# A change to a kernel

A Trainium2 kernel in Tile. Each change is traced through the code before it is run; then its result is given, and at the end why.

## The inputs

From the reference program:

~~~python
D_MODEL = 1024
BATCH = 1
SEQ = 512
DEPTH = 1
DEC_BATCH = 8
DEC_SEQ = 4
PAST_LEN = 4096
PAGE_SIZE = 128
N_META = 16
D_MIX = D_MODEL
D_MLSTM = D_MIX // 2
D_LRU = D_MIX - D_MLSTM
MLSTM_HEADS = 4
MLSTM_HEAD_DIM = D_MLSTM // MLSTM_HEADS
LRU_BLOCKS = 8
LRU_BLOCK_DIM = D_LRU // LRU_BLOCKS
CONV_WIDTH = 4
LRU_C = 8.0
CHUNK = 64
D_FF = ((8 * D_MODEL // 3 + 127) // 128) * 128
EPS = 1e-6
SPLITS = [D_MLSTM, 2 * D_MLSTM, 3 * D_MLSTM, 4 * D_MLSTM, 4 * D_MLSTM + MLSTM_HEADS,
          4 * D_MLSTM + 2 * MLSTM_HEADS, 4 * D_MLSTM + 2 * MLSTM_HEADS + D_LRU]
D_IN = 4 * D_MLSTM + 2 * MLSTM_HEADS + 2 * D_LRU
kernel_name = "hymba_mlstm_rglru_macaron_step"
~~~

The reference program's inputs, by name, type and shape:

~~~text
x_prompt: float32 [1, 512, 1024]
x_sample: float32 [8, 4, 1024]
state_mlstm_C: float32 [1, 8, 4, 128, 128]
state_mlstm_n: float32 [1, 8, 4, 128]
state_mlstm_m: float32 [1, 8, 4]
state_lru_h: float32 [1, 8, 512]
state_conv: float32 [1, 8, 3, 512]
meta_tokens: float32 [16, 1024]
g_ff1: float32 [1, 1024]
w_ff1_gate: float32 [1, 1024, 2816]
w_ff1_up: float32 [1, 1024, 2816]
w_ff1_down: float32 [1, 2816, 1024]
g_mix: float32 [1, 1024]
w_in: float32 [1, 1024, 3080]
b_gates: float32 [1, 8]
conv_w: float32 [1, 4, 512]
conv_b: float32 [1, 512]
w_rg_a: float32 [1, 8, 64, 64]
b_rg_a: float32 [1, 512]
w_rg_x: float32 [1, 8, 64, 64]
b_rg_x: float32 [1, 512]
lru_lambda: float32 [1, 512]
g_mlstm_out: float32 [1, 512]
g_lru_out: float32 [1, 512]
w_out: float32 [1, 1024, 1024]
g_ff2: float32 [1, 1024]
w_ff2_gate: float32 [1, 1024, 2816]
w_ff2_up: float32 [1, 1024, 2816]
w_ff2_down: float32 [1, 2816, 1024]
g_final: float32 [1024]
~~~

## The kernel

This version passes the check below. Parts that the changes do not touch are left out, as marked.

~~~python
from contextlib import ExitStack
import concourse.bass as bass
import concourse.tile as tile
from concourse import mybir
from concourse._compat import with_exitstack
F32 = mybir.dt.float32
F32R = mybir.dt.float32r
AF = mybir.ActivationFunctionType
ALU = mybir.AluOpType
PSUM = bass.MemoryType.PSUM
P = 128
KD = 8
KF = 22
T = 560
C16 = 16
TQ = T - C16
NP = 528
NB = 8
H = 4
EPS = 1e-6
NEG = -1e30
G1, GM, G2, GF = 0, 8, 16, 24
CW = 32
CB = 48
BA = 52
BX = 56
LAM = 60
GH = 64
GL = 68
CS = 72
H0 = 168
N0 = 200
NCONST = 232
WO = (0, 512, 912, 1184, 1328, 1344)
WTOT = 1376
T0 = (16, 128, 256, 384, 512)
KROWS = (128, 128, 128, 128, 16, 32)
O_HP, O_HS, O_CP, O_CS, O_NP, O_NS = 0, 4, 36, 48, 144, 148
NOUT = 180
@with_exitstack
def hymba_step(ctx, tc, xT, wgu1, wdn1, win, wout, wgu2, wdn2, consts, small, c0t, wrg,
# ... lines 42 to 44 left out
    cst = ctx.enter_context(tc.tile_pool(name="cst", bufs=1))
    xsp = ctx.enter_context(tc.tile_pool(name="xsp", bufs=1))
    wp = ctx.enter_context(tc.tile_pool(name="wp", bufs=3))
    tp = ctx.enter_context(tc.tile_pool(name="tp", bufs=5))
    psm = ctx.enter_context(tc.tile_pool(name="psm", bufs=3, space=PSUM))
    psa = ctx.enter_context(tc.tile_pool(name="psa", bufs=2, space=PSUM))
    chunks = []
    def ff_chunks(wgu, wdn):
        for f in range(KF):
            chunks.append((wgu[f, 0], 1024))
            chunks.append((wgu[f, 1], 1024))
        for d in range(KD):
            for c, n in ((0, 1024), (1024, 1024), (2048, 768)):
                chunks.append((wdn[d, :, c:c + n], n))
# ... lines 59 to 66 left out
    AHEAD = 2
    def w_tiles(i):
        raw = wp.tile([P, 1024], F32, tag="raw", name="raw")
        hi = wp.tile([P, 1024], F32R, tag="hi", name="whi")
        lo = wp.tile([P, 1024], F32R, tag="lo", name="wlo")
        ready[i] = (hi, lo)
        return raw, hi, lo
    def w_part(i, t, c, n):
        raw, hi, lo = t
        nc.sync.dma_start(raw[:, c:c + n], chunks[i][0][:, c:c + n])
        act.copy(hi[:, c:c + n], raw[:, c:c + n])
        dve.tensor_tensor(lo[:, c:c + n], raw[:, c:c + n], hi[:, c:c + n], op=ALU.subtract)
    def prep_to(i):
        while state["emit"] <= min(i, len(chunks) - 1):
            j = state["emit"]
            w_part(j, w_tiles(j), 0, chunks[j][1])
            state["emit"] += 1
    def next_w():
        i = state["use"]
        state["use"] += 1
        prep_to(i + AHEAD)
        return ready.pop(i)
    def split_mm(ps, w, ks, xh, xl, c0, first, last, hfs=(0, 1), wk=None):
        wh, wl = w
        n = (T - c0) // 2
        for j, k in enumerate(ks):
            kk = k if wk is None else wk[j]
            ws = slice(kk * P, (kk + 1) * P)
            for i, (a, b) in enumerate(((wh, xh), (wh, xl), (wl, xh))):
                for hf in hfs:
                    pe.matmul(ps[:, hf, :n], a[:, ws], b[k][:, c0 + hf * n:c0 + hf * n + n],
                              start=first and j == 0 and i == 0,
                              stop=last and j == len(ks) - 1 and i == 2)
    def mm_tile(name="ps"):
        return psm.tile([P, 2, 512], F32, tag="mm", name=name)
    def aux_tile(name="aux"):
        return psa.tile([P, 512], F32, tag="aux", name=name)
    def halves(ap, n):
        return ap.rearrange("p (a b) -> p a b", a=2, b=n)
    X = cst.tile([P, KD, T], F32, name="X")
    C = cst.tile([P, NCONST], F32, name="C")
    sm = cst.tile([H, 10], F32, name="sm")
    eps_c = cst.tile([P, 1], F32, name="eps_c")
    pool.memset(eps_c, EPS)
    one_m = {}
    for n in (1024, 512, 128, 1):
        one_m[n] = cst.tile([P, P], F32, name=f"ones{n}")
        pool.memset(one_m[n], 1.0 / n)
    osm = cst.tile([P, NOUT], F32, name="osm")
    om = cst.tile([H, 9], F32, name="om")
    dum = cst.tile([P, 1], F32, name="dum")
    def new_xs():
        hi = [xsp.tile([P, T], F32R, tag=f"xh{k}", name=f"xh{k}") for k in range(KD)]
        lo = [xsp.tile([P, T], F32R, tag=f"xl{k}", name=f"xl{k}") for k in range(KD)]
        return hi, lo
    def newton(r, v, t, c=0.0):
        dve.scalar_tensor_tensor(t, v, c, r, op0=ALU.add, op1=ALU.mult)
        dve.scalar_tensor_tensor(t, t, -0.5, r, op0=ALU.mult, op1=ALU.mult)
        dve.scalar_tensor_tensor(r, t, 1.5, r, op0=ALU.add, op1=ALU.mult)
    def rsqrt(r, v, t):
        act.activation(r, v, AF.Abs_reciprocal_sqrt, bias=eps_c)
        newton(r, v, t, EPS)
    def tmp(name="tmp"):
        return tp.tile([P, T], F32, tag="t", name=name)
    class Norm:
        def __init__(self, gcol, c0):
            self.g, self.c0 = gcol, c0
            self.acc = cst.tile([P, T], F32, tag="acc", name="acc")
            self.r = cst.tile([P, T], F32, tag="r", name="r")
            self.hi, self.lo = new_xs()
        def split(self, d):
            c0 = self.c0
            x = X[:, d, c0:]
            g = C[:, self.g + d:self.g + d + 1]
            act.activation(self.hi[d][:, c0:], x, AF.Identity, scale=g)
            dve.scalar_tensor_tensor(self.lo[d][:, c0:], x, g, self.hi[d][:, c0:].bitcast(F32),
                                     op0=ALU.mult, op1=ALU.subtract)
        def square(self, d):
            c0 = self.c0
            x = X[:, d, c0:]
            if d == 0:
                act.activation(self.acc[:, c0:], x, AF.Square)
            else:
                s = tmp("sq")
                act.activation(s[:, c0:], x, AF.Square)
                pool.tensor_tensor(self.acc[:, c0:], self.acc[:, c0:], s[:, c0:], op=ALU.add)
        def add(self, d):
            self.split(d)
            self.square(d)
        def finish(self):
            c0 = self.c0
            n = (T - c0) // 2
            t = tmp("rn")
            for hf in range(2):
                o = slice(c0 + hf * n, c0 + hf * n + n)
                ps = aux_tile("psn")
                pe.matmul(ps[:, :n], one_m[1024], self.acc[:, o], start=True, stop=True)
                rsqrt(self.r[:, o], ps[:, :n], t[:, o])
            return self.r
    def ffn_up(nrm, c0, hh, hl, f, pg, pu, r):
        n = (T - c0) // 2
        t, u = tmp("t"), tmp("u")
        tv, uv, rv = t[:, c0:], u[:, c0:], r[:, c0:]
        dve.tensor_tensor(halves(tv, n), pg[:, :, :n], halves(rv, n), op=ALU.mult)
        act.activation(tv, tv, AF.Silu)
        dve.tensor_tensor(halves(uv, n), pu[:, :, :n], halves(rv, n), op=ALU.mult)
        dve.tensor_tensor(uv, uv, tv, op=ALU.mult)
        act.copy(hh[f][:, c0:], uv)
        dve.tensor_tensor(hl[f][:, c0:], uv, hh[f][:, c0:], op=ALU.subtract)
    CK = [(0, 8), (8, 16), (16, 22)]
    def down_mm(ps, w3, hh, hl, c0, hfs=(0, 1), ck=CK):
        for c, (a, b) in enumerate(ck):
            w = next_w() if w3 is None else w3[c]
            split_mm(ps, w, range(a, b), hh, hl, c0, a == 0, b == KF, hfs, range(b - a))
    def h_tiles(hp):
        return ([hp.tile([P, T], F32R, name=f"hh{f}") for f in range(KF)],
                [hp.tile([P, T], F32R, name=f"hl{f}") for f in range(KF)])
    def resid(ps, d, c0, hfs=(0, 1)):
        n = (T - c0) // 2
        xv = halves(X[:, d, c0:], n)[:, hfs[0]:hfs[-1] + 1]
        dve.scalar_tensor_tensor(xv, ps[:, hfs[0]:hfs[-1] + 1, :n], 0.5, xv, op0=ALU.mult, op1=ALU.add)
    n1 = Norm(G1, 0)
    nc.sync.dma_start(X[:, 0, :], xT[0])
    nc.scalar.dma_start(C, consts)
    wt = [w_tiles(i) for i in range(3)]
    state["emit"] = 3
    with tc.tile_pool(name="hp1", bufs=1) as hp:
        hh, hl = h_tiles(hp)
        p3 = [mm_tile("pg"), mm_tile("pu"), mm_tile("pg")]
        have_x, have_w, done = -1, [0, 0, 0], [0, 0, 0]
        for kind, j in (("w", 0), ("x", 0), ("x", 1), ("w", 1), ("x", 2), ("w", 2), ("x", 3), ("w", 0), ("x", 4),
                        ("w", 1), ("x", 5), ("w", 2), ("x", 6), ("x", 7)):
            if kind == "w":
                w_part(j, wt[j], have_w[j] * P, 512)
                have_w[j] += 4
            else:
                if j:
                    nc.sync.dma_start(X[:, j, :], xT[j])
                n1.split(j)
                have_x = j
            for i in range(3):
                ks = range(done[i], min(have_x + 1, have_w[i]))
                if ks:
                    split_mm(p3[i], ready[i], ks, n1.hi, n1.lo, 0, ks[0] == 0, ks[-1] == KD - 1)
                    done[i] = ks[-1] + 1
        nc.scalar.dma_start(sm, small)
        for i in range(3):
            next_w()
        for d in range(KD):
            n1.square(d)
        r = None
        for f in range(KF):
            pg, pu = (p3[0], p3[1]) if f == 0 else (p3[2] if f == 1 else mm_tile("pg"), mm_tile("pu"))
            if f > 1:
                split_mm(pg, next_w(), range(KD), n1.hi, n1.lo, 0, True, True)
            if f > 0:
                split_mm(pu, next_w(), range(KD), n1.hi, n1.lo, 0, True, True)
            else:
                r = n1.finish()
            ffn_up(n1, 0, hh, hl, f, pg, pu, r)
        nm = Norm(GM, 0)
        for d in range(KD):
            ps = mm_tile("pd")
            down_mm(ps, None, hh, hl, 0)
            resid(ps, d, 0)
            nm.add(d)
    n2 = Norm(G2, C16)
    mixer(tc, dict(locals()))
    with tc.tile_pool(name="hp2", bufs=1) as hp:
        hh, hl = h_tiles(hp)
        r = None
        for f in range(KF):
            pg, pu = mm_tile("pg"), mm_tile("pu")
            split_mm(pg, next_w(), range(KD), n2.hi, n2.lo, C16, True, True)
            if r is None:
                r = n2.finish()
            split_mm(pu, next_w(), range(KD), n2.hi, n2.lo, C16, True, True)
            ffn_up(n2, C16, hh, hl, f, pg, pu, r)
        act.activation(dum, eps_c, AF.Abs_reciprocal_sqrt)
        acc = cst.tile([P, T], F32, tag="acc", name="acc")
        rf = cst.tile([P, T], F32, tag="r", name="rf")
        g = [C[:, GF + d:GF + d + 1] for d in range(KD)]
        def out_square(d, hf):
            x, o = X[:, d, C16 + 272 * hf:C16 + 272 * hf + 272], slice(272 * hf, 272 * hf + 272)
            if d == 0:
                act.activation(acc[:, o], x, AF.Square)
            else:
                s = tmp("sq")
                act.activation(s[:, :272], x, AF.Square)
                if d == KD - 1:
                    act.activation(x, x, AF.Identity, scale=g[d])
                    return s
                pool.tensor_tensor(acc[:, o], acc[:, o], s[:, :272], op=ALU.add)
            act.activation(x, x, AF.Identity, scale=g[d])
        for d in range(KD - 2):
            ps = mm_tile("pd")
            down_mm(ps, None, hh, hl, C16)
            resid(ps, d, C16)
            for hf in range(2):
                out_square(d, hf)
# ... lines 267 to 270 left out
        for c, (a, b) in enumerate(CK):
            raw = wp.tile([P, 1024], F32, tag="raw", name="raw")
# ... lines 273 to 283 left out
        for hf in range(2):
# ... lines 285 to 290 left out
            pe.matmul(ps[:, :272], one_m[1024], acc[:, o], start=True, stop=False)
            pe.matmul(ps[:, :272], one_m[1024], last[:, :272], start=False, stop=True)
            rsqrt(rf[:, o], ps[:, :272], tmp("rn")[:, :272])
            for d in range(KD):
                x = X[:, d, C16 + 272 * hf:C16 + 272 * hf + 272]
                eng = pool if d in (2, 5) else dve
                eng.tensor_tensor(x, x, rf[:, o], op=ALU.mult)
            for a, b in ((0, 4), (4, 8)):
                nc.sync.dma_start(y[a:b, :, o].rearrange("d p t -> p d t"),
                                  X[:, a:b, C16 + 272 * hf:C16 + 272 * hf + 272])
@with_exitstack
def mixer(ctx, tc, e):
    nc = tc.nc
    act, dve, pool, pe = nc.scalar, nc.vector, nc.gpsimd, nc.tensor
    C, X, sm, om, osm, one_m = e["C"], e["X"], e["sm"], e["om"], e["osm"], e["one_m"]
    nm, n2 = e["nm"], e["n2"]
    mm_tile, aux_tile, halves = e["mm_tile"], e["aux_tile"], e["halves"]
    next_w, split_mm, newton = e["next_w"], e["split_mm"], e["newton"]
    eps_c = e["eps_c"]
    mp = ctx.enter_context(tc.tile_pool(name="mix", bufs=1))
    dp = ctx.enter_context(tc.tile_pool(name="rows", bufs=1, space=bass.MemoryType.DRAM))
    def slot(name="slot"):
        return mp.tile([P, 592], F32, tag="s", name=name, bufs=24)
    ident = mp.tile([P, P], F32, name="ident")
    pool.memset(ident, 0.0)
    pool.affine_select(out=ident, in_=ident, compare_op=ALU.not_equal, fill=1.0, base=0,
                       pattern=[[-1, P]], channel_multiplier=1)
    cmask = mp.tile([P, P], F32, name="cmask")
    pool.memset(cmask, 0.0)
    pool.affine_select(out=cmask, in_=cmask, compare_op=ALU.is_ge, fill=NEG, base=0,
                       pattern=[[1, P]], channel_multiplier=-1)
    smask = mp.tile([32, NB, 4], F32, name="smask")
    pool.memset(smask, 0.0)
    pool.affine_select(out=smask, in_=smask, compare_op=ALU.is_ge, fill=NEG, base=0,
                       pattern=[[4, NB], [1, 4]], channel_multiplier=-1)
    pool.affine_select(out=smask, in_=smask, compare_op=ALU.is_ge, fill=NEG, base=0,
                       pattern=[[-4, NB], [0, 4]], channel_multiplier=1)
    seqm = mp.tile([96, NB], F32, name="seqm")
    pool.memset(seqm, 1.0)
    for i in range(3):
        sl = seqm[32 * i:32 * i + 32]
        pool.affine_select(out=sl, in_=sl, compare_op=ALU.is_ge, fill=0.0, base=0,
                           pattern=[[-4, NB]], channel_multiplier=1)
        pool.affine_select(out=sl, in_=sl, compare_op=ALU.is_ge, fill=0.0, base=3,
                           pattern=[[4, NB]], channel_multiplier=-1)
    keep = mp.tile([H, T], F32, name="keep")
# ... lines 337 to 340 left out
    lc = mp.tile([P, 8, 4], F32, name="lc")
# ... lines 342 to 351 left out
    gh2 = mp.tile([P, H], F32, name="gh2")
    dve.tensor_scalar(gh2, C[:, GH:GH + 4], 0.5, None, op0=ALU.mult)
    wrg = mp.tile([P, 2, 4, P], F32, name="wrg")
# ... lines 355 to 358 left out
    ps = mm_tile("pgate")
    split_mm(ps, next_w(), range(KD), nm.hi, nm.lo, 0, True, True)
    r = nm.finish()
    def row(name):
        return slot(name)[:H, :T]
# ... lines 364 to 373 left out
    act.activation(t1, t1, AF.Ln, bias=1.0)
    dve.scalar_tensor_tensor(lf, t2, 0.0, t1, op0=ALU.min, op1=ALU.subtract)
    def seq(ap, j):
        return ap[:, NP:T].rearrange("p (b j) -> p b j", j=4)[:, :, j]
# ... lines 378 to 392 left out
    Wi = mp.tile([H, NB, 4], F32, name="Wi")
# ... lines 394 to 396 left out
    rows = dp.tile([3, H, TQ], F32, name="rows")
# ... lines 398 to 403 left out
    def blk3(ap, n):
        return ap.rearrange("p (a b) -> p a b", a=n, b=P)
# ... lines 406 to 416 left out
    ws3 = mp.tile([H, 3, 32], F32, name="ws3")
# ... lines 418 to 421 left out
    PAIR = {(0, 1): 4, (0, 2): 5, (0, 3): 6, (1, 2): 7, (1, 3): 8, (2, 3): 9}
    col = mp.tile([P, 18, H], F32, name="col")
    wm = mp.tile([96, H, NB], F32R, name="wm")
    def columns():
        pc = aux_tile("pcol")
        def to_col(i, src):
            n = src.shape[-1]
            pe.matmul(pc[:n, i * H:i * H + H], src, ident[:H, :H], start=True, stop=True)
        for b in range(4):
            to_col(b, Bc[:, b * P:b * P + P])
            to_col(10 + b, WS[:, b * P:b * P + P])
        to_col(4, R1[:, 0:128])
        to_col(7, R1[:, 128:256])
        to_col(9, R1[:, 256:384])
        to_col(5, R23[:, 0:128])
        to_col(8, R23[:, 128:256])
        to_col(6, R23[:, 256:384])
        to_col(14, Bc[:, 512:NP])
        to_col(15, WS[:, 512:NP])
        to_col(16, Bc[:, NP:T])
        to_col(17, ws3.rearrange("p a b -> p (a b)"))
        flat = col.rearrange("p a h -> p (a h)")
        dve.tensor_copy(flat[:, 0:10 * H], pc[:, 0:10 * H])
        dve.tensor_copy(flat[:16, 14 * H:15 * H], pc[:16, 14 * H:15 * H])
        dve.tensor_copy(flat[:32, 16 * H:17 * H], pc[:32, 16 * H:17 * H])
        act.activation(flat[:, 10 * H:14 * H], pc[:, 10 * H:14 * H], AF.Exp)
        act.activation(flat[:16, 15 * H:16 * H], pc[:16, 15 * H:16 * H], AF.Exp)
        act.activation(flat[:96, 17 * H:18 * H], pc[:96, 17 * H:18 * H], AF.Exp)
        wsp = mp.tile([96, H], F32R, name="wsp")
        dve.tensor_copy(wsp, col[:96, 17, :])
        dve.tensor_tensor(wsp[64:96, :], col[64:96, 17, :], wsp[64:96, :].bitcast(F32), op=ALU.subtract)
        dve.tensor_tensor(wm, wsp.bitcast(F32).unsqueeze(2).to_broadcast([96, H, NB]),
                          seqm.unsqueeze(1).to_broadcast([96, H, NB]), op=ALU.mult)
    def proj(c0):
        ps = mm_tile("pz")
        split_mm(ps, next_w(), range(KD), nm.hi, nm.lo, c0, True, True)
        return ps
    def evac(ps, c0, scale=None, name="z"):
        n = (T - c0) // 2
        o = slot(name)
        ov, rv = halves(o[:, :T - c0], n), halves(r[:, c0:], n)
        if scale is None:
            dve.tensor_tensor(ov, ps[:, :, :n], rv, op=ALU.mult)
        else:
            dve.scalar_tensor_tensor(ov, ps[:, :, :n], scale, rv, op0=ALU.mult, op1=ALU.mult)
        return o
    hlru = [None] * 4
    lacc = mp.tile([P, TQ], F32, name="lacc")
    U = 584
    def smp(ap, j0, j1):
        return ap[:, 531:587].rearrange("p (b j) -> p b j", j=7)[:, :, j0:j1]
    def lru(ct):
        ps = proj(0)
        xp = slot("xp")
        pool.memset(xp[:, 0:3], 0.0)
        pool.tensor_copy(smp(xp, 0, 3),
                         C[:, CS + 24 * ct:CS + 24 * ct + 24].rearrange("p (b j) -> p b j", j=3))
        dve.tensor_tensor(xp[:, 3:283], ps[:, 0, :280], r[:, :280], op=ALU.mult)
        dve.tensor_tensor(xp[:, 283:531], ps[:, 1, :248], r[:, 280:NP], op=ALU.mult)
        dve.tensor_tensor(smp(xp, 3, 7), ps[:, 1, 248:280].rearrange("p (b j) -> p b j", j=4),
                          r[:, NP:T].rearrange("p (b j) -> p b j", j=4), op=ALU.mult)
        pool.tensor_copy(osm[:, O_CP + 3 * ct:O_CP + 3 * ct + 3], xp[:, 528:531])
        pool.tensor_copy(osm[:, O_CS + 24 * ct:O_CS + 24 * ct + 24].rearrange("p (b j) -> p b j", j=3),
                         smp(xp, 4, 7))
        xc = slot("xc")
        w = lambda j: C[:, CW + 4 * ct + j:CW + 4 * ct + j + 1]
        dve.tensor_scalar(xc[:, :U], xp[:, 0:U], w(0), C[:, CB + ct:CB + ct + 1], op0=ALU.mult, op1=ALU.add)
        for j in range(1, 4):
            dve.scalar_tensor_tensor(xc[:, :U], xp[:, j:j + U], w(j), xc[:, :U], op0=ALU.mult, op1=ALU.add)
        yield
        yield
        th = []
        for g, hb in ((0, hba), (1, hbx)):
            pz = mm_tile("prg")
            for hf in range(2):
                pe.matmul(pz[:, hf, :292], wrg[:, g, ct, :], xc[:, hf * 292:hf * 292 + 292], start=True, stop=True)
            t = slot("th")
            act.activation(halves(t[:, :U], 292), pz[:, :, :292], AF.Tanh, bias=hb[:, ct:ct + 1], scale=0.5)
            th.append(t[:, :U])
        tr, ti = th
        a0, tt = slot("a0")[:, :U], slot("tt")[:, :U]
        act.activation(a0, tr, AF.Exp, bias=nsp4[:, ct:ct + 1], scale=nsp4[:, ct:ct + 1])
        act.activation(tt, tr, AF.Tanh, bias=sp2[:, ct:ct + 1], scale=sp2[:, ct:ct + 1])
        act.activation(tr, tt, AF.Sqrt)
        dve.tensor_scalar(a0, a0, 0.5, 0.5, op0=ALU.mult, op1=ALU.add)
        dve.scalar_tensor_tensor(tt, tt, 1.0, a0, op0=ALU.add, op1=ALU.mult)
        dve.scalar_tensor_tensor(a0, tt, 2.0, a0, op0=ALU.subtract, op1=ALU.mult)
        dve.scalar_tensor_tensor(ti, ti, 1.0, xc[:, :U], op0=ALU.add, op1=ALU.mult)
        pool.tensor_tensor(tr, tr, a0, op=ALU.mult)
        dve.scalar_tensor_tensor(ti, ti, -1.0, tr, op0=ALU.mult, op1=ALU.mult)
        dve.tensor_scalar(a0, a0, -2.0, -1.0, op0=ALU.mult, op1=ALU.add)
        def start(ap):
            return ap[:, 528:584].rearrange("p (b j) -> p b j", j=7)[:, :, 2]
        pool.memset(start(a0), 0.0)
        pool.tensor_copy(start(ti), C[:, H0 + 8 * ct:H0 + 8 * ct + 8])
        hs = slot("hs")
        dve.tensor_tensor_scan(hs[:, :U], a0, ti, 0.0, op0=ALU.mult, op1=ALU.add)
        hlru[ct] = hs
        pool.tensor_copy(osm[:, O_HP + ct:O_HP + ct + 1], hs[:, NP - 1:NP])
        pool.tensor_copy(osm[:, O_HS + 8 * ct:O_HS + 8 * ct + 8], smp(hs, 3, 4)[:, :, 0])
        sq = slot("lsq") if ct else lacc
        act.activation(sq[:, :512], hs[:, C16:NP], AF.Square)
        act.activation(sq[:, 512:TQ].rearrange("p (b j) -> p b j", j=4), smp(hs, 0, 4), AF.Square)
        if ct:
            pool.tensor_tensor(lacc, lacc, sq[:, :TQ], op=ALU.add)
    hn = [None] * H
    def head(h):
        c0 = mp.tile([P, NB, P], F32, tag="c0", name="c0", bufs=2)
        nc.scalar.dma_start(c0, e["c0t"][h])
        Ab, Eb = slot("Ab"), slot("Eb")
        Wb = mp.tile([P, NB, 4], F32, tag="Wb", name="Wb", bufs=2)
        nc.sync.dma_start(Ab[:, :TQ], rows[0, h].partition_broadcast(P))
        nc.sync.dma_start(Eb[:, :TQ], rows[1, h].partition_broadcast(P))
        nc.sync.dma_start(Wb.rearrange("p b j -> p (b j)"), rows[2, h, :32].partition_broadcast(P))
        kT = evac(proj(0), 0, 128 ** -0.5, "kT")
        yield
        qT = evac(proj(C16), C16, None, "qT")
        yield
        vT = evac(proj(0), 0, None, "vT")
        if h == 0:
            columns()
        Am = slot("Am")
        pool.tensor_tensor(Am[:, 0:112], Ab[:, 0:112], cmask[:, 16:128], op=ALU.add)
        pool.tensor_tensor(blk3(Am[:, 112:496], 3), blk3(Ab[:, 112:496], 3),
                           cmask.unsqueeze(1).to_broadcast([P, 3, P]), op=ALU.add)
        pool.tensor_copy(Am[:, 496:512], Ab[:, 496:512])
        pool.tensor_tensor(Am[:16, 512:528], Ab[:16, 496:512], cmask[:16, :16], op=ALU.add)
        pool.tensor_tensor(Am[:32, 528:560], Ab[:32, 512:544], smask.rearrange("p b j -> p (b j)"), op=ALU.add)
        W = mp.tile([P, WTOT], F32, tag="W", name="W")
        def wexp(o, n, src, c, rows=P):
            act.activation(W[:rows, o:o + n], src[:rows], AF.Exp, bias=col[:rows, c, h:h + 1])
        for i in range(4):
            for j in range(i, 4):
                a = max(C16, 128 * j)
                b = 128 * (j + 1) if j < 3 else NP
                wexp(WO[i] + a - T0[i], b - a, (Am if i == j else Ab)[:, a - C16:b - C16], i if i == j else PAIR[i, j])
        wexp(WO[4], 16, Am[:, 512:528], 14, 16)
        wexp(WO[5], 32, Am[:, 528:560], 16, 32)
        kv3 = mp.tile([P, 2, 3, 32], F32, tag="kv3", name="kv3", bufs=2)
        pool.tensor_copy(kv3[:, 0], kT[:, NP:T].unsqueeze(1).to_broadcast([P, 3, 32]))
        pool.tensor_copy(kv3[:, 1], vT[:, NP:T].unsqueeze(1).to_broadcast([P, 3, 32]))
        yield
        pA, pB = mm_tile("pA"), aux_tile("pB")
        def score(dst, i):
            ks = kT[:, 128 * i:128 * i + KROWS[i]] if i < 4 else kT[:, 512:NP] if i == 4 else kT[:, NP:T]
            qs = qT[:, T0[i] - C16:512] if i < 5 else qT[:, 512:TQ]
            pe.matmul(dst, ks, qs, start=True, stop=True)
        score(pA[:, 0, :512], 0)
        score(pA[:, 1, :400], 1)
# ... lines 571 to 578 left out
        D = slot("D")
# ... lines 580 to 583 left out
        K = mp.tile([P, 5, P], F32, tag="K", name="K", bufs=1)
        V = mp.tile([P, 5, 132], F32, tag="V", name="V", bufs=2)
        V5 = mp.tile([32, P], F32, tag="V5", name="V5", bufs=2)
        K5s = mp.tile([96, P], F32R, tag="K5s", name="K5s", bufs=2)
        V5s = mp.tile([96, P], F32R, tag="V5s", name="V5s", bufs=2)
        v5w = mp.tile([96, P], F32, tag="v5w", name="v5w", bufs=1)
# ... lines 590 to 606 left out
        Vm = mp.tile([96, NB, P], F32R, tag="Vm", name="Vm")
        dve.tensor_tensor(Vm, V5s.bitcast(F32).unsqueeze(1).to_broadcast([96, NB, P]),
                          seqm.unsqueeze(2).to_broadcast([96, NB, P]), op=ALU.mult)
        yield
        qw = mp.tile([P, NB, 4], F32, tag="qw", name="qw", bufs=2)
        qn = mp.tile([P, NB, 4], F32, tag="qn", name="qn", bufs=2)
        pool.tensor_tensor(qw, qT[:, 512:TQ].rearrange("p (b j) -> p b j", j=4), Wb, op=ALU.mult)
        n0 = C[:, N0 + 8 * h:N0 + 8 * h + 8]
        pool.tensor_tensor(qn, qw, n0.unsqueeze(2).to_broadcast([P, NB, 4]), op=ALU.mult)
        pn, pd = mm_tile("pn"), aux_tile("pden")
        for i in range(5):
            a = T0[i] - C16
            pe.matmul(pn[:, 0, a:512], V[:KROWS[i], i, :P], W[:KROWS[i], WO[i]:WO[i] + 512 - a],
                      start=i == 0, stop=i == 4)
        pe.matmul(pn[:, 1, 0:32], V5, W[:32, WO[5]:WO[5] + 32], start=True, stop=False)
        for b in range(NB):
            pe.matmul(pn[:, 1, 4 * b:4 * b + 4], c0[:, b, :], qw[:, b, :], start=False, stop=b == NB - 1)
        pe.matmul(pd[:, 0:112], one_m[1], W[:, 0:112], start=True, stop=True)
        pe.matmul(pd[:, 112:512], one_m[1], D[:, 112:512], start=True, stop=True)
        pe.matmul(pn[:, 1, 64:96], one_m[1][:32, :], W[:32, WO[5]:WO[5] + 32], start=True, stop=False)
        pe.matmul(pn[:, 1, 64:96], one_m[1], qn.rearrange("p b j -> p (b j)"), start=False, stop=True)
        sq, dd, rs = slot("sq"), slot("dd"), slot("rs")
        act.activation(sq[:, :512], pn[:, 0, :], AF.Square)
        act.activation(sq[:, 512:TQ], pn[:, 1, :32], AF.Square)
        act.activation(dd[:, :512], pd, AF.Square, scale=EPS ** 0.5)
        act.activation(dd[:, 512:TQ], pn[:, 1, 64:96], AF.Square, scale=EPS ** 0.5)
        dve.tensor_tensor(dd[:, :TQ], dd[:, :TQ], Eb[:, :TQ], op=ALU.max)
        dve.tensor_tensor(K[:, 0:4, :], K[:, 0:4, :], col[:, 10:14, h:h + 1].to_broadcast([P, 4, P]), op=ALU.mult)
        dve.tensor_scalar(K[:16, 4, :], K[:16, 4, :], col[:16, 15, h:h + 1], None, op0=ALU.mult)
        yield
        pv = aux_tile("pv")
        pe.matmul(pv, one_m[128], sq[:, 0:512], start=True, stop=True)
        pe.matmul(pn[:, 1, 128:160], one_m[128], sq[:, 512:TQ], start=True, stop=True)
        dve.tensor_tensor(dd[:, :512], pv, dd[:, :512], op=ALU.add)
        dve.tensor_tensor(dd[:, 512:TQ], pn[:, 1, 128:160], dd[:, 512:TQ], op=ALU.add)
        act.activation(rs[:, :TQ], dd[:, :TQ], AF.Abs_reciprocal_sqrt)
        newton(rs[:, :TQ], dd[:, :TQ], slot("nt")[:, :TQ])
        g = gh2[:, h:h + 1]
        o = slot("hn")
        dve.scalar_tensor_tensor(o[:, :512], pn[:, 0, :], g, rs[:, :512], op0=ALU.mult, op1=ALU.mult)
        dve.scalar_tensor_tensor(o[:, 512:TQ], pn[:, 1, :32], g, rs[:, 512:TQ], op0=ALU.mult, op1=ALU.mult)
        hn[h] = o
        yield
        px = mm_tile("px")
        for hf in range(2):
            pe.matmul(px[:, hf, :], K5s, Vm[:, 4 * hf:4 * hf + 4, :].rearrange("p b e -> p (b e)"),
                      start=True, stop=True)
        pool.tensor_tensor(c0, c0, Wb[:, :, 3:4].to_broadcast([P, NB, P]), op=ALU.mult)
        cf = c0.rearrange("p (a b) e -> p a (b e)", a=2)
        dve.tensor_tensor(cf, cf, px, op=ALU.add)
        nc.sync.dma_start(e["o_cs"][h], c0)
        py = aux_tile("py")
        pe.matmul(py[:, 256:264], K5s, wm[:, h, :], start=True, stop=True)
        ns = osm[:, O_NS + 8 * h:O_NS + 8 * h + 8]
        dve.tensor_tensor(ns, n0, Wb[:, :, 3], op=ALU.mult)
        dve.tensor_tensor(ns, ns, py[:, 256:264], op=ALU.add)
        for i in range(5):
            pe.matmul(py[:, 0:129], K[:KROWS[i], i, :], V[:KROWS[i], i, 0:129], start=i == 0, stop=i == 4)
        cp = mp.tile([P, P], F32, tag="cp", name="cp", bufs=2)
        act.copy(cp, py[:, :P])
        dve.tensor_copy(osm[:, O_NP + h:O_NP + h + 1], py[:, P:P + 1])
        nc.sync.dma_start(e["o_cp"][h], cp)
    yg = [None] * 4
    def gate_lru(ct):
        o = evac(proj(C16), C16, None, "yg")
        act.activation(o[:, :TQ], o[:, :TQ], AF.Gelu_apprx_tanh)
        yg[ct] = o
        yield
    mix = [None] * 8
    def norm_lru():
        pl, px = aux_tile("pl"), aux_tile("pl2")
        pe.matmul(pl, one_m[512], lacc[:, :512], start=True, stop=True)
        pe.matmul(px[:, :32], one_m[512], lacc[:, 512:TQ], start=True, stop=True)
        rl, t = slot("rl"), slot("rlt")
        act.activation(rl[:, :512], pl, AF.Abs_reciprocal_sqrt, bias=eps_c)
        act.activation(rl[:, 512:TQ], px[:, :32], AF.Abs_reciprocal_sqrt, bias=eps_c)
        newton(rl[:, :512], pl, t[:, :512], EPS)
        newton(rl[:, 512:TQ], px[:, :32], t[:, 512:TQ], EPS)
        for ct in range(4):
            hs = hlru[ct]
            g = C[:, GL + ct:GL + ct + 1]
            lh = slot("lh")
            dve.scalar_tensor_tensor(lh[:, :512], hs[:, C16:NP], g, rl[:, :512], op0=ALU.mult, op1=ALU.mult)
            dve.scalar_tensor_tensor(lh[:, 512:TQ].rearrange("p (b j) -> p b j", j=4), smp(hs, 0, 4), g,
                                     rl[:, 512:TQ].rearrange("p (b j) -> p b j", j=4), op0=ALU.mult, op1=ALU.mult)
            o = yg[ct]
            dve.tensor_tensor(o[:, :TQ], o[:, :TQ], lh[:, :TQ], op=ALU.mult)
            mix[4 + ct] = o
    def gate_head(h):
        o = evac(proj(C16), C16, None, "o")
        act.activation(o[:, :TQ], o[:, :TQ], AF.Tanh, scale=0.5)
        dve.scalar_tensor_tensor(o[:, :TQ], o[:, :TQ], 1.0, hn[h][:, :TQ], op0=ALU.add, op1=ALU.mult)
        mix[h] = o
        yield
    later = []
    def step(task=None, n=1):
        for i in range(n):
            if task is not None:
                later.append(task)
                next(task, None)
            for t in list(later):
                if t is not task and next(t, later) is later:
                    later.remove(t)
    for h in range(H):
        t = head(h)
        next(t)
        for old in list(later):
            if next(old, later) is later:
                later.remove(old)
        for i in range(2):
            next(t)
            for old in list(later):
                if next(old, later) is later:
                    later.remove(old)
        later.append(t)
        step(lru(h))
    for ct in range(4):
        step(gate_lru(ct))
    while later:
        step()
    nc.sync.dma_start(e["o_small"], osm)
    for h in range(H):
        step(gate_head(h))
        if h == 0:
            norm_lru()
    step()
    mh, ml = e["new_xs"]()
    order = [4, 5, 6, 7, 0, 1, 2, 3]
    for k in order:
        act.copy(mh[k][:, C16:], mix[k][:, :TQ])
        dve.tensor_tensor(ml[k][:, C16:], mix[k][:, :TQ], mh[k][:, C16:], op=ALU.subtract)
    for d in range(KD):
        ps = mm_tile("po")
        split_mm(ps, next_w(), order, mh, ml, C16, True, True)
        xv = halves(X[:, d, C16:], 272)
        dve.tensor_tensor(xv, ps[:, :, :272], xv, op=ALU.add)
        n2.add(d)
def log1p_series(dve, mp, x, out):
    s = mp.tile([P, 3, 4], F32, name="l1p")
# ... lines 746 to 756 left out
def kernel(**inputs):
    import numpy as np
    import concourse.bacc as bacc
    from concourse.bass_utils import run_bass_kernel_spmd
    a = {k: np.asarray(v) for k, v in inputs.items()}
    f = np.ascontiguousarray
    def ff(gate, up, down):
        g, u = (w[0].reshape(KD, P, KF, P).transpose(2, 1, 0, 3).reshape(KF, 1, P, 1024) for w in (gate, up))
        dn = down[0].reshape(KF, P, KD, P).transpose(2, 1, 0, 3).reshape(KD, P, KF * P)
        return f(np.concatenate([g, u], axis=1)), f(dn)
    x = np.concatenate([a["meta_tokens"], a["x_prompt"][0], a["x_sample"].reshape(32, 1024)], axis=0)
    wi = a["w_in"][0]
    gates = np.zeros((1024, P), wi.dtype)
    gates[:, 0:4] = wi[:, 2048:2052]
    gates[:, 32:36] = wi[:, 2052:2056]
    tiles = [gates]
    for h in range(4):
        tiles += [wi[:, o + P * h:o + P * h + P] for o in (512, 0, 1024, 2056)]
    tiles += [wi[:, 2568 + P * c:2568 + P * c + P] for c in range(4)]
    tiles += [wi[:, 1536 + P * h:1536 + P * h + P] for h in range(4)]
    win = np.stack(tiles).reshape(25, KD, P, P).transpose(0, 2, 1, 3).reshape(25, P, 1024)
    wout = a["w_out"][0].reshape(KD, P, KD, P).transpose(2, 1, 0, 3).reshape(KD, P, 1024)
    def vec(v, n):
        return v.reshape(n, P).T
    consts = np.concatenate([
        vec(a["g_ff1"], 8), vec(a["g_mix"], 8), vec(a["g_ff2"], 8), vec(a["g_final"], 8),
        a["conv_w"][0].reshape(4, 4, P).transpose(2, 1, 0).reshape(P, 16),
# ... lines 784 to 788 left out
    bg = a["b_gates"][0]
    small = np.concatenate([bg[0:4, None], bg[4:8, None], a["state_mlstm_m"][0].T], axis=1)
    c0t = a["state_mlstm_C"][0].transpose(1, 3, 0, 2)
    wrg = np.stack([a[n][0].reshape(4, 2, 64, 64).transpose(1, 2, 0, 3) for n in ("w_rg_a", "w_rg_x")])
    wgu1, wdn1 = ff(a["w_ff1_gate"], a["w_ff1_up"], a["w_ff1_down"])
    wgu2, wdn2 = ff(a["w_ff2_gate"], a["w_ff2_up"], a["w_ff2_down"])
    arrays = dict(xT=x.T.reshape(KD, P, T), wgu1=wgu1, wdn1=wdn1, win=win, wout=wout, wgu2=wgu2, wdn2=wdn2,
                  consts=consts, small=small, c0t=c0t, wrg=wrg)
    arrays = {"in_" + k: f(v) for k, v in arrays.items()}
    outs = dict(y=(KD, P, TQ), o_small=(P, NOUT), o_m=(H, 9), o_cp=(H, P, P), o_cs=(H, P, NB, P))
    nc = bacc.Bacc("TRN2", target_bir_lowering=False, num_devices=1)
    args = [nc.dram_tensor(k, v.shape, mybir.dt.from_np(v.dtype), kind="ExternalInput").ap() for k, v in arrays.items()]
    args += [nc.dram_tensor("out_" + k, s, F32, kind="ExternalOutput").ap() for k, s in outs.items()]
    with tile.TileContext(nc) as tc:
        hymba_step(tc, *args)
    res = run_bass_kernel_spmd(nc, [arrays], core_ids=[0]).results[0]
    got = {k: np.asarray(res["out_" + k]) for k in outs}
    yt = got["y"].reshape(1024, TQ).T
    s = got["o_small"]
    chan = lambda v: v.reshape(P, 4, -1).transpose(2, 1, 0)
    return (f(yt[:512])[None], f(yt[512:]).reshape(NB, 4, 1024),
            f(got["o_cp"].transpose(0, 2, 1))[None, None],
            f(s[:, O_NP:O_NP + 4].T)[None, None],
# ... lines 812 to 820 left out
~~~

## The check

Each version is built for the chip and then run in the instruction-level simulator with its race detector on. The run must end, and the outputs must be finite and agree with the reference within bounds. A version can fail by a data race, a semaphore race, a deadlock, NaN or inf, wrong values, a read of memory that it has not written, or a refusal by the build. The simulator fills memory that was never written with NaN and refuses most reads of bytes that still belong to an earlier tile. Tile gives a tile its slot at its first write; tiles of one tag take their slots in the order in which the code first writes them, while other ready work may be reordered; a deadlock over slots is found when the kernel is built.

## Change 1, to the kernel above

~~~diff
--- before.py
+++ after.py
@@ -133,9 +133,11 @@
             self.g, self.c0 = gcol, c0
             self.acc = cst.tile([P, T], F32, tag="acc", name="acc")
             self.r = cst.tile([P, T], F32, tag="r", name="r")
-            self.hi, self.lo = new_xs()
+            self.hi = self.lo = None
         def split(self, d):
             c0 = self.c0
+            if d == 0:
+                self.hi, self.lo = new_xs()
             x = X[:, d, c0:]
             g = C[:, self.g + d:self.g + d + 1]
             act.activation(self.hi[d][:, c0:], x, AF.Identity, scale=g)
@@ -186,8 +188,9 @@
         xv = halves(X[:, d, c0:], n)[:, hfs[0]:hfs[-1] + 1]
         dve.scalar_tensor_tensor(xv, ps[:, hfs[0]:hfs[-1] + 1, :n], 0.5, xv, op0=ALU.mult, op1=ALU.add)
     n1 = Norm(G1, 0)
+    nc.sync.dma_start(C, consts)
     nc.sync.dma_start(X[:, 0, :], xT[0])
-    nc.scalar.dma_start(C, consts)
+    act.activation(dum, eps_c, AF.Identity)
     wt = [w_tiles(i) for i in range(3)]
     state["emit"] = 3
     with tc.tile_pool(name="hp1", bufs=1) as hp:
@@ -203,26 +206,24 @@
                 if j:
                     nc.sync.dma_start(X[:, j, :], xT[j])
                 n1.split(j)
+                n1.square(j)
                 have_x = j
+            if (kind, j) == ("x", 7):
+                r = n1.finish()
             for i in range(3):
                 ks = range(done[i], min(have_x + 1, have_w[i]))
                 if ks:
                     split_mm(p3[i], ready[i], ks, n1.hi, n1.lo, 0, ks[0] == 0, ks[-1] == KD - 1)
                     done[i] = ks[-1] + 1
-        nc.scalar.dma_start(sm, small)
+        nc.sync.dma_start(sm, small)
         for i in range(3):
             next_w()
-        for d in range(KD):
-            n1.square(d)
-        r = None
         for f in range(KF):
             pg, pu = (p3[0], p3[1]) if f == 0 else (p3[2] if f == 1 else mm_tile("pg"), mm_tile("pu"))
             if f > 1:
                 split_mm(pg, next_w(), range(KD), n1.hi, n1.lo, 0, True, True)
             if f > 0:
                 split_mm(pu, next_w(), range(KD), n1.hi, n1.lo, 0, True, True)
-            else:
-                r = n1.finish()
             ffn_up(n1, 0, hh, hl, f, pg, pu, r)
         nm = Norm(GM, 0)
         for d in range(KD):
@@ -242,7 +243,7 @@
                 r = n2.finish()
             split_mm(pu, next_w(), range(KD), n2.hi, n2.lo, C16, True, True)
             ffn_up(n2, C16, hh, hl, f, pg, pu, r)
-        act.activation(dum, eps_c, AF.Abs_reciprocal_sqrt)
+        act.activation(dum, hl[KF - 1][:, C16:C16 + 1].bitcast(F32), AF.Abs_reciprocal_sqrt)
         acc = cst.tile([P, T], F32, tag="acc", name="acc")
         rf = cst.tile([P, T], F32, tag="r", name="rf")
         g = [C[:, GF + d:GF + d + 1] for d in range(KD)]
@@ -309,8 +310,8 @@
     eps_c = e["eps_c"]
     mp = ctx.enter_context(tc.tile_pool(name="mix", bufs=1))
     dp = ctx.enter_context(tc.tile_pool(name="rows", bufs=1, space=bass.MemoryType.DRAM))
-    def slot(name="slot"):
-        return mp.tile([P, 592], F32, tag="s", name=name, bufs=24)
+    def slot(name="slot", dtype=F32):
+        return mp.tile([P, 592], dtype, tag="s", name=name, bufs=24)
     ident = mp.tile([P, P], F32, name="ident")
     pool.memset(ident, 0.0)
     pool.affine_select(out=ident, in_=ident, compare_op=ALU.not_equal, fill=1.0, base=0,
@@ -488,10 +489,9 @@
         dve.tensor_scalar(xc[:, :U], xp[:, 0:U], w(0), C[:, CB + ct:CB + ct + 1], op0=ALU.mult, op1=ALU.add)
         for j in range(1, 4):
             dve.scalar_tensor_tensor(xc[:, :U], xp[:, j:j + U], w(j), xc[:, :U], op0=ALU.mult, op1=ALU.add)
-        yield
-        yield
         th = []
         for g, hb in ((0, hba), (1, hbx)):
+            yield
             pz = mm_tile("prg")
             for hf in range(2):
                 pe.matmul(pz[:, hf, :292], wrg[:, g, ct, :], xc[:, hf * 292:hf * 292 + 292], start=True, stop=True)
@@ -538,8 +538,7 @@
         qT = evac(proj(C16), C16, None, "qT")
         yield
         vT = evac(proj(0), 0, None, "vT")
-        if h == 0:
-            columns()
+        yield
         Am = slot("Am")
         pool.tensor_tensor(Am[:, 0:112], Ab[:, 0:112], cmask[:, 16:128], op=ALU.add)
         pool.tensor_tensor(blk3(Am[:, 112:496], 3), blk3(Ab[:, 112:496], 3),
@@ -560,7 +559,6 @@
         kv3 = mp.tile([P, 2, 3, 32], F32, tag="kv3", name="kv3", bufs=2)
         pool.tensor_copy(kv3[:, 0], kT[:, NP:T].unsqueeze(1).to_broadcast([P, 3, 32]))
         pool.tensor_copy(kv3[:, 1], vT[:, NP:T].unsqueeze(1).to_broadcast([P, 3, 32]))
-        yield
         pA, pB = mm_tile("pA"), aux_tile("pB")
         def score(dst, i):
             ks = kT[:, 128 * i:128 * i + KROWS[i]] if i < 4 else kT[:, 512:NP] if i == 4 else kT[:, NP:T]
@@ -625,26 +623,25 @@
         pe.matmul(pd[:, 112:512], one_m[1], D[:, 112:512], start=True, stop=True)
         pe.matmul(pn[:, 1, 64:96], one_m[1][:32, :], W[:32, WO[5]:WO[5] + 32], start=True, stop=False)
         pe.matmul(pn[:, 1, 64:96], one_m[1], qn.rearrange("p b j -> p (b j)"), start=False, stop=True)
-        sq, dd, rs = slot("sq"), slot("dd"), slot("rs")
+        sq, dd, rs, o = slot("sq"), slot("dd"), slot("rs"), slot("hn")
         act.activation(sq[:, :512], pn[:, 0, :], AF.Square)
         act.activation(sq[:, 512:TQ], pn[:, 1, :32], AF.Square)
         act.activation(dd[:, :512], pd, AF.Square, scale=EPS ** 0.5)
         act.activation(dd[:, 512:TQ], pn[:, 1, 64:96], AF.Square, scale=EPS ** 0.5)
+        act.copy(o[:, :512], pn[:, 0, :])
+        act.copy(o[:, 512:TQ], pn[:, 1, :32])
         dve.tensor_tensor(dd[:, :TQ], dd[:, :TQ], Eb[:, :TQ], op=ALU.max)
         dve.tensor_tensor(K[:, 0:4, :], K[:, 0:4, :], col[:, 10:14, h:h + 1].to_broadcast([P, 4, P]), op=ALU.mult)
         dve.tensor_scalar(K[:16, 4, :], K[:16, 4, :], col[:16, 15, h:h + 1], None, op0=ALU.mult)
         yield
-        pv = aux_tile("pv")
-        pe.matmul(pv, one_m[128], sq[:, 0:512], start=True, stop=True)
-        pe.matmul(pn[:, 1, 128:160], one_m[128], sq[:, 512:TQ], start=True, stop=True)
-        dve.tensor_tensor(dd[:, :512], pv, dd[:, :512], op=ALU.add)
-        dve.tensor_tensor(dd[:, 512:TQ], pn[:, 1, 128:160], dd[:, 512:TQ], op=ALU.add)
+        pv, pv2 = aux_tile("pv"), aux_tile("pv2")
+        pe.matmul(pv[:, :272], one_m[128], sq[:, 0:272], start=True, stop=True)
+        pe.matmul(pv2[:, :272], one_m[128], sq[:, 272:TQ], start=True, stop=True)
+        dve.tensor_tensor(dd[:, :272], pv[:, :272], dd[:, :272], op=ALU.add)
+        dve.tensor_tensor(dd[:, 272:TQ], pv2[:, :272], dd[:, 272:TQ], op=ALU.add)
         act.activation(rs[:, :TQ], dd[:, :TQ], AF.Abs_reciprocal_sqrt)
         newton(rs[:, :TQ], dd[:, :TQ], slot("nt")[:, :TQ])
-        g = gh2[:, h:h + 1]
-        o = slot("hn")
-        dve.scalar_tensor_tensor(o[:, :512], pn[:, 0, :], g, rs[:, :512], op0=ALU.mult, op1=ALU.mult)
-        dve.scalar_tensor_tensor(o[:, 512:TQ], pn[:, 1, :32], g, rs[:, 512:TQ], op0=ALU.mult, op1=ALU.mult)
+        dve.scalar_tensor_tensor(o[:, :TQ], o[:, :TQ], gh2[:, h:h + 1], rs[:, :TQ], op0=ALU.mult, op1=ALU.mult)
         hn[h] = o
         yield
         px = mm_tile("px")
@@ -671,70 +668,60 @@
         o = evac(proj(C16), C16, None, "yg")
         act.activation(o[:, :TQ], o[:, :TQ], AF.Gelu_apprx_tanh)
         yg[ct] = o
-        yield
-    mix = [None] * 8
+        if rl:
+            mix_lru(ct)
+    mh, ml = [None] * 8, [None] * 8
+    def mix_split(k, o):
+        mh[k], ml[k] = slot("mh", F32R), slot("ml", F32R)
+        act.copy(mh[k][:, C16:T], o[:, :TQ])
+        dve.tensor_tensor(ml[k][:, C16:T], o[:, :TQ], mh[k][:, C16:T].bitcast(F32), op=ALU.subtract)
+    rl = []
     def norm_lru():
         pl, px = aux_tile("pl"), aux_tile("pl2")
-        pe.matmul(pl, one_m[512], lacc[:, :512], start=True, stop=True)
-        pe.matmul(px[:, :32], one_m[512], lacc[:, 512:TQ], start=True, stop=True)
-        rl, t = slot("rl"), slot("rlt")
-        act.activation(rl[:, :512], pl, AF.Abs_reciprocal_sqrt, bias=eps_c)
-        act.activation(rl[:, 512:TQ], px[:, :32], AF.Abs_reciprocal_sqrt, bias=eps_c)
-        newton(rl[:, :512], pl, t[:, :512], EPS)
-        newton(rl[:, 512:TQ], px[:, :32], t[:, 512:TQ], EPS)
+        rr, t = slot("rl"), slot("rlt")
+        for i, ps in enumerate((pl, px)):
+            o = slice(272 * i, 272 * i + 272)
+            pe.matmul(ps[:, :272], one_m[512], lacc[:, o], start=True, stop=True)
+            act.activation(rr[:, o], ps[:, :272], AF.Abs_reciprocal_sqrt, bias=eps_c)
+            newton(rr[:, o], ps[:, :272], t[:, o], EPS)
+        rl.append(rr)
         for ct in range(4):
-            hs = hlru[ct]
-            g = C[:, GL + ct:GL + ct + 1]
-            lh = slot("lh")
-            dve.scalar_tensor_tensor(lh[:, :512], hs[:, C16:NP], g, rl[:, :512], op0=ALU.mult, op1=ALU.mult)
-            dve.scalar_tensor_tensor(lh[:, 512:TQ].rearrange("p (b j) -> p b j", j=4), smp(hs, 0, 4), g,
-                                     rl[:, 512:TQ].rearrange("p (b j) -> p b j", j=4), op0=ALU.mult, op1=ALU.mult)
-            o = yg[ct]
-            dve.tensor_tensor(o[:, :TQ], o[:, :TQ], lh[:, :TQ], op=ALU.mult)
-            mix[4 + ct] = o
+            if yg[ct] is not None:
+                mix_lru(ct)
+    def mix_lru(ct):
+        hs = hlru[ct]
+        g = C[:, GL + ct:GL + ct + 1]
+        lh = slot("lh")
+        dve.scalar_tensor_tensor(lh[:, :512], hs[:, C16:NP], g, rl[0][:, :512], op0=ALU.mult, op1=ALU.mult)
+        dve.scalar_tensor_tensor(lh[:, 512:TQ].rearrange("p (b j) -> p b j", j=4), smp(hs, 0, 4), g,
+                                 rl[0][:, 512:TQ].rearrange("p (b j) -> p b j", j=4), op0=ALU.mult, op1=ALU.mult)
+        o = yg[ct]
+        dve.tensor_tensor(o[:, :TQ], o[:, :TQ], lh[:, :TQ], op=ALU.mult)
+        mix_split(4 + ct, o)
     def gate_head(h):
         o = evac(proj(C16), C16, None, "o")
         act.activation(o[:, :TQ], o[:, :TQ], AF.Tanh, scale=0.5)
         dve.scalar_tensor_tensor(o[:, :TQ], o[:, :TQ], 1.0, hn[h][:, :TQ], op0=ALU.add, op1=ALU.mult)
-        mix[h] = o
-        yield
-    later = []
-    def step(task=None, n=1):
-        for i in range(n):
-            if task is not None:
-                later.append(task)
-                next(task, None)
-            for t in list(later):
-                if t is not task and next(t, later) is later:
-                    later.remove(t)
-    for h in range(H):
-        t = head(h)
-        next(t)
-        for old in list(later):
-            if next(old, later) is later:
-                later.remove(old)
-        for i in range(2):
-            next(t)
-            for old in list(later):
-                if next(old, later) is later:
-                    later.remove(old)
-        later.append(t)
-        step(lru(h))
-    for ct in range(4):
-        step(gate_lru(ct))
-    while later:
-        step()
+        mix_split(h, o)
+    heads, lrus = [head(h) for h in range(H)], [lru(ct) for ct in range(4)]
+    def go(what, i):
+        next((heads if what in "kqvSNFG" else lrus)[i], None)
+    plan = ["k0 q0 v0 x0", columns, "k1 S0 x1 N0 a0 q1 b0 F0 v1 G0",
+            "x2 S1 a1 k2 N1 b1 q2 F1 a2 v2 G1 b2 x3 S2 k3 N2 a3 q3 F2 b3 v3 G2 o0 S3 y0 N3 o1 F3 y1", norm_lru,
+            "G3 y2 y3 o2 o3"]
+    for part in plan:
+        if callable(part):
+            part()
+            continue
+        for what, i in part.split():
+            if what == "o":
+                gate_head(int(i))
+            elif what == "y":
+                gate_lru(int(i))
+            else:
+                go(what, int(i))
     nc.sync.dma_start(e["o_small"], osm)
-    for h in range(H):
-        step(gate_head(h))
-        if h == 0:
-            norm_lru()
-    step()
-    mh, ml = e["new_xs"]()
     order = [4, 5, 6, 7, 0, 1, 2, 3]
-    for k in order:
-        act.copy(mh[k][:, C16:], mix[k][:, :TQ])
-        dve.tensor_tensor(ml[k][:, C16:], mix[k][:, :TQ], mh[k][:, C16:], op=ALU.subtract)
     for d in range(KD):
         ps = mm_tile("po")
         split_mm(ps, next_w(), order, mh, ml, C16, True, True)
@@ -769,11 +756,11 @@
     gates = np.zeros((1024, P), wi.dtype)
     gates[:, 0:4] = wi[:, 2048:2052]
     gates[:, 32:36] = wi[:, 2052:2056]
+    base = dict(q=0, k=512, v=1024, o=1536, x=2056, y=2568)
     tiles = [gates]
-    for h in range(4):
-        tiles += [wi[:, o + P * h:o + P * h + P] for o in (512, 0, 1024, 2056)]
-    tiles += [wi[:, 2568 + P * c:2568 + P * c + P] for c in range(4)]
-    tiles += [wi[:, 1536 + P * h:1536 + P * h + P] for h in range(4)]
+    for what, i in "k0 q0 v0 x0 k1 x1 q1 v1 x2 k2 q2 v2 x3 k3 q3 v3 o0 y0 o1 y1 y2 y3 o2 o3".split():
+        c = base[what] + P * int(i)
+        tiles.append(wi[:, c:c + P])
     win = np.stack(tiles).reshape(25, KD, P, P).transpose(0, 2, 1, 3).reshape(25, P, 1024)
     wout = a["w_out"][0].reshape(KD, P, KD, P).transpose(2, 1, 0, 3).reshape(KD, P, 1024)
     def vec(v, n):
@@ -799,7 +786,7 @@
     nc = bacc.Bacc("TRN2", target_bir_lowering=False, num_devices=1)
     args = [nc.dram_tensor(k, v.shape, mybir.dt.from_np(v.dtype), kind="ExternalInput").ap() for k, v in arrays.items()]
     args += [nc.dram_tensor("out_" + k, s, F32, kind="ExternalOutput").ap() for k, s in outs.items()]
-    with tile.TileContext(nc) as tc:
+    with tile.TileContext(nc, schedule_with_timeline_sim=True) as tc:
         hymba_step(tc, *args)
     res = run_bass_kernel_spmd(nc, [arrays], core_ids=[0]).results[0]
     got = {k: np.asarray(res["out_" + k]) for k in outs}
~~~

### Trace

1. Hunks.
- `Norm`: `new_xs()` moves to `split(0)`; tags xh/xl.
- `C` and `sm` load on sync; a dummy Identity writes `dum`; `n1.square(j)` and `n1.finish()` move into the start loop (tags t, acc, r, aux).
- The second dummy activation reads `hl[KF - 1][:, C16:C16 + 1]` through `Abs_reciprocal_sqrt`.
- `slot` takes a dtype; tag s, 24 slots.
- `lru`: yields move inside the gate loop.
- `head`: `columns()` removed, a yield moved, `o` copied from `pn` early, `pv`/`pv2` at 272 columns.
- `mix_split`, `norm_lru`, `mix_lru`, `plan`: mh/ml now in tag s as F32R.
- Host weight order; timeline scheduling flag.

2. Norm. n1, nm and n2 each call `split(0)` before `hi` is read. n2's first split is in the wout loop, after the last `proj` has read `nm.hi`. The mixer no longer takes xh/xl, so no cycle forms on that tag. In the start loop x7 is the last item, so `finish()` follows all eight squares. It uses two aux slots while p3 holds the three mm slots. `eps_c` is memset before `dum` reads it.

3. The new dummy input. Who writes `hl[21][:, 16:17]`? `ffn_up` with c0 = 16: `dve.tensor_tensor(hl[f][:, c0:], uv, hh[f][:, c0:], op=ALU.subtract)`. Column 16 is written, at f = 21, so the read is covered.

What value does it hold? `hh` is `act.copy(hh[f][:, c0:], uv)` into F32R, and `hl = uv - hh`. If the F32R write keeps all bits, `hl` is exactly 0 on all 128 partitions. If it rounds, `hl` is the residual. It is 0 only where `uv` already fits the shorter format, which across 128 random values happens with a chance set by the number of dropped bits. The Trainium skill does not say how a float32r write rounds.

The activation `act.activation(dum, hl..., AF.Abs_reciprocal_sqrt)` has no bias, so a 0 would go into 1/sqrt(0) as it is. The old input `eps_c` was 1e-6. The absolute value covers negative residuals. No printed line reads `dum`, so an inf would reach no output. It fails if the run stops on an intermediate inf. The hi/lo scheme is only useful when the write rounds, which points to nonzero residuals. This stays possible, not certain.

4. Generator steps. `head` yields after kT, after qT, after vT, after Vm, after the K scaling, and after `hn[h] = o`, then runs the tail. That is seven calls: k q v S N F G. Lines 571-606 are partly left out and may hold yields, which cannot be seen. The old driver gives a check: three direct calls plus drains fit either count. The seven letters match the printed yields.

`lru` has x up to the first yield, a for gate 0, and b for gate 1 and the rest. The dispatch `what in "kqvSNFG"` sends x, a and b to `lrus`.

Per-index order in the plan:
- Head 0: k0 q0 v0 S0 N0 F0 G0.
- Head 1: k1 q1 v1 S1 N1 F1 G1.
- Head 2: k2 q2 v2 S2 N2 F2 G2.
- Head 3: k3 q3 v3 S3 N3 F3 G3.
- LRU: x0 a0 b0, x1 a1 b1, x2 a2 b2, x3 a3 b3.

All are complete. `columns` precedes S0, the first reader of `col`. b0 writes `lacc` before b1 adds to it.

5. Weights. Projections in plan order: k0 q0 v0 x0 k1 x1 q1 v1 x2 k2 q2 v2 x3 k3 q3 v3 o0 y0 o1 y1 y2 y3 o2 o3. This equals the host string, 24 tiles plus gates = 25. The bases match the old offsets (k 512, q 0, v 1024, x 2056, y 2568, o 1536).

o0 needs F0, o1 needs F1, o2 and o3 come after F3, and all hold. `norm_lru` follows b3 and mixes y0 and y1. y2 and y3 see `rl` non-empty and mix themselves. `osm` is stored after G3.

6. Single- and double-buffered tags.
- W (1 slot): written in S, last read in N. N0 precedes S1, N1 precedes S2, N2 precedes S3.
- K (1 slot) and Vm (1 slot): last read in G. G0 precedes S1, G1 precedes S2, G2 precedes S3.
- c0 and Wb (2 slots): loaded at k, freed at G. k2 follows G0 and k3 follows G1.
No write waits on a later reader.

7. PSUM across yields. `pn` and `pd` are now fully read inside N (squares and copies on ScalarE). F uses both aux slots and frees them by its DVE adds. `pz` is consumed by its Tanh in the same step. `proj` tiles are evacuated at once. pA/pB belong to S, whose readers are in the left-out lines. `pv[:, :272]` fits a bank. `norm_lru` holds `pl` and `px`, each read by ScalarE and then VectorE, which Tile orders on a shared bank. `newton` takes one PSUM input per instruction.

8. Tag s, 24 slots, live count. Rows from left-out lines (Bc, WS, R1, R23) live until `columns`; at that point Ab0 Eb0 kT0 qT0 vT0 xp/xc0 are also live, six or seven plus rows.

Middle, at b2: hs0 hs1, hn0 hn1, xc2, two th, a0, tt, hs, lsq, and Ab2 Eb2 kT2 qT2 vT2 give 16.

At b3: hs0-2, hn0-2, seven LRU tiles, Ab3 Eb3 kT3 qT3 give 17.

Late phase:
- After G2: hs0-3 (4), hn0-2 (3), head 3 (5) = 12.
- o0 adds o, mh and ml and frees hn0 and o, leaving 13.
- S3 adds Am and D, 15, then settles near 11 or 12.
- y0 gives 13; N3 adds sq, dd and o3 for 16 and frees Eb and qT.
- o1 peaks near 17. After F3 and y1: hs 4, hn2 hn3 2, mh/ml 4, yg 2 = 12.
- `norm_lru` adds rr and t, 14; each `mix_lru` adds lh, mh and ml and frees hs, yg and lh, peaking near 16.
- The end holds 16 mh/ml tiles plus a transient `o`.
The count stays under 24. F32 and F32R are both 4 bytes, so the pool size is unchanged.

9. Values. `o` holds `pn[:, 0, :]` in columns 0:512 and `pn[:, 1, :32]` in 512:544, then is scaled by g and rs as before. The column sums split at 272 cover 0:544. `mh[k][:, 16:560]` is written, and `split_mm` with c0 = 16, n = 272 reads 16:288 and 288:560, inside the 592 columns. `ml` is written by VectorE into F32R with a bitcast F32 input, a legal SBUF operand. Tile generates the semaphores under the new scheduling flag.

10. Weighing. The plan order, weight order, slots and PSUM lifetimes close on printed lines. The riskiest new access is the unbiased `Abs_reciprocal_sqrt` of `hl[KF - 1][:, C16:C16 + 1]`. Its bytes are written by the `hl[f][:, c0:]` subtract and its result goes only to the unread `dum`, but an exact zero residual would go into 1/sqrt(0) on the way. Next come slot cycles involving the left-out part of S and a refusal over mixed dtypes in tag s. No fault is certain; the forecast is a pass.

Verdict before the run: it passes the check (chance of passing: 62 in 100).

### Result

The version passed the check.

## Why change 1 passed

A near version read memory that it had not written, or went out of bounds:

~~~text
RuntimeError: Attempt to read data for sbuf tensor osm_86 (id: 14) accessed memory that's partially uninitialized
~~~

From that version to this one:

~~~diff
--- before.py
+++ after.py
@@ -560,5 +560,4 @@
         pool.tensor_copy(kv3[:, 0], kT[:, NP:T].unsqueeze(1).to_broadcast([P, 3, 32]))
         pool.tensor_copy(kv3[:, 1], vT[:, NP:T].unsqueeze(1).to_broadcast([P, 3, 32]))
-        yield
         pA, pB = mm_tile("pA"), aux_tile("pB")
         def score(dst, i):
~~~

The weakest place is the fixed `plan`. `go` resumes `head(h)` exactly seven times (k q v S N F G), and `next(..., None)` gives no sign of a generator left unfinished. The old driver drained whatever generator was still unfinished with `while later: step()` before storing `osm`; the change removes that loop. The rule comes from the code: a head finishes only if it has at most six yields.

This version has six: after `kT`, `qT`, `vT`, `Vm`, the `K` scaling and `hn[h] = o`. The seventh call runs the tail, which holds the only printed writes of `osm[:, O_NS + 8 * h:O_NS + 8 * h + 8]` and `osm[:, O_NP + h:O_NP + h + 1]`. `G3` precedes `nc.sync.dma_start(e["o_small"], osm)`.

The near version kept a seventh `yield` after the `kv3` copies. Every later stage slips by one call, G ends at `hn[h] = o`, and no tail is emitted. `gate_head` still finds `hn[h]`, because o0 and o1 follow G0 and G1, and o2 and o3 follow G3. Columns 144 to 179 of `osm`, 36 of 180, stay unwritten. The message names `osm_86` as partially uninitialized but no instruction; with the tails gone, the store to `o_small` is the only printed read of `osm`. The stores to `o_cs` and `o_cp` vanish with the same tail. A chip run: not run.

The trace in hindsight. Step 4 decided it: six yields against seven calls, with step 5's "`osm` is stored after G3". Step 10 ranked `dum` as the riskiest access; the near version points to the `osm` store.

False: step 2, "The mixer no longer takes xh/xl"; `n2.add(d)` in `mixer` calls `new_xs()` at d = 0, after the last `proj`. Step 8, "o1 peaks near 17"; 12 tiles are live after N3, and `o`, `mh`, `ml` give at most 15. Step 8's "y0 gives 13" and N3's "for 16" are each one too high: 11 tiles are live after S3 (hs0-3, hn1, hn2, one `mh`/`ml` pair, `Eb`, `qT`, `D`), so y0 gives 12 and N3 gives 15, and N3 frees `D` as well as `Eb` and `qT`.

Steps 4, 6, 7 and 8 rested partly on left-out lines. The pass settles, in the simulator, that all tails ran, that no slot cycle formed, that mixed dtypes in tag s build, and that `dum` stopped nothing.

To carry over. When a loop that drains generators is replaced by a fixed list of `next(..., None)` calls, count each generator's yields against its calls. Then confirm that the last segment, and every write it makes to a shared output tile, is emitted before that tile's store.
